# A change to a kernel

A Trainium2 kernel in Tile. Each change is traced through the code before it is run; then its result is given, and at the end why.

## The inputs

From the reference program:

~~~python
D_MODEL = 1024
BATCH = 1
SEQ = 1024
DEPTH = 1
MEM_LEN = 256
EPS = 1e-6
GLA_HEADS = 4
GLA_DK = 64
GLA_DV = 128
GLA_RANK = 16
GLA_TAU = 16.0
GLA_CHUNK = 64
SWA_HEADS = 8
SWA_KV_HEADS = 2
SWA_DH = 64
WINDOW = 128
REL_BUCKETS = 32
REL_MAX_DIST = 128
CROSS_HEADS = 4
CROSS_DH = D_MODEL // CROSS_HEADS
D_FF = 2816
CONV_WIDTH = 3
GLA_KW = GLA_HEADS * GLA_DK
GLA_VW = GLA_HEADS * GLA_DV
SWA_QW = SWA_HEADS * SWA_DH
SWA_KVW = SWA_KV_HEADS * SWA_DH
D_MIX = GLA_VW + SWA_QW
IN_SPLITS = (GLA_KW, GLA_KW, GLA_VW, GLA_VW, GLA_RANK, SWA_QW, SWA_KVW, SWA_KVW)
D_IN = 2320
kernel_name = "hybrid_gla_swa_parallel_heads"
_drawn_inputs = setup_inputs
def setup_inputs(seed: int = 0) -> dict:
    key = jax.random.key(seed)
    ks = jax.random.split(key, 24)
    f32 = jnp.float32
    def nrm(k, shape, scale):
        return jax.random.normal(k, shape, f32) * scale
    def gain(k, shape):
        return 1.0 + 0.02 * jax.random.normal(k, shape, f32)
    return {
        "x": nrm(ks[0], (BATCH, SEQ, D_MODEL), 1.0),
        "mem": nrm(ks[1], (BATCH, MEM_LEN, D_MODEL), 1.0),
        "norm_mix": gain(ks[2], (DEPTH, D_MODEL)),
        "w_in": nrm(ks[3], (DEPTH, D_MODEL, D_IN), D_MODEL ** -0.5),
        "w_alpha": nrm(ks[4], (DEPTH, GLA_RANK, GLA_KW), GLA_RANK ** -0.5),
        "b_alpha": nrm(ks[5], (DEPTH, GLA_KW), 0.1),
        "gla_gain": gain(ks[6], (DEPTH, GLA_DV)),
        "rel_bias": nrm(ks[7], (REL_BUCKETS, SWA_HEADS), 0.5),
        "sinks": nrm(ks[8], (DEPTH, SWA_HEADS), 0.5),
        "w_out": nrm(ks[9], (DEPTH, D_MIX, D_MODEL), D_MIX ** -0.5),
        "norm_cross": gain(ks[10], (DEPTH, D_MODEL)),
        "norm_mem": gain(ks[11], (DEPTH, D_MODEL)),
        "w_q_c": nrm(ks[12], (DEPTH, D_MODEL, D_MODEL), D_MODEL ** -0.5),
        "w_k_c": nrm(ks[13], (DEPTH, D_MODEL, D_MODEL), D_MODEL ** -0.5),
        "w_v_c": nrm(ks[14], (DEPTH, D_MODEL, D_MODEL), D_MODEL ** -0.5),
        "w_o_c": nrm(ks[15], (DEPTH, D_MODEL, D_MODEL), D_MODEL ** -0.5),
        "norm_ffn": gain(ks[16], (DEPTH, D_MODEL)),
        "w_up": nrm(ks[17], (DEPTH, D_MODEL, 2 * D_FF), D_MODEL ** -0.5),
        "conv_w": nrm(ks[18], (DEPTH, CONV_WIDTH, 2 * D_FF), CONV_WIDTH ** -0.5),
        "conv_b": nrm(ks[19], (DEPTH, 2 * D_FF), 0.01),
        "w_down": nrm(ks[20], (DEPTH, D_FF, D_MODEL), D_FF ** -0.5),
        "norm_final": gain(ks[21], (D_MODEL,)),
    }
def setup_inputs(seed=0):
    import zlib
    import numpy as np
    out = dict(_drawn_inputs(seed))
    spreads = {}
    factors = {'norm_mix': 3.032,
     'b_alpha': 2.792,
     'gla_gain': 6.208,
     'sinks': 28.939,
     'norm_cross': 8.0,
     'norm_mem': 8.0,
     'norm_ffn': 12.017,
     'conv_b': 24.029,
     'norm_final': 7.523}
    for name, (base, spread) in spreads.items():
        noise = np.random.default_rng([zlib.crc32(name.encode()), seed]).standard_normal(out[name].shape)
        drawn = base * np.exp(spread * noise) if base else spread * noise
        out[name] = __import__('jax').numpy.asarray(drawn.astype(out[name].dtype))
    for name, factor in factors.items():
        out[name] = (out[name] * factor).astype(out[name].dtype)
    return out
~~~

## The kernel

This version passes the check below. Parts that the changes do not touch are left out, as marked.

~~~python
import math
from contextlib import ExitStack, contextmanager
import numpy as np
import concourse.bass as bass
import concourse.tile as tile
from concourse import mybir
from concourse.masks import make_identity
F32 = mybir.dt.float32
F32R = mybir.dt.float32r
BF16 = mybir.dt.bfloat16
I32 = mybir.dt.int32
AF = mybir.ActivationFunctionType
ALU = mybir.AluOpType
PSUM = bass.MemoryType.PSUM
DRAM = bass.MemoryType.DRAM
P = 128
T = 1024
D = 1024
NT = T // P
NK = D // P
MEM = 256
DFF = 2816
NJ = DFF // P
EPS = 1e-6
# ... lines 25 to 31 stand in the diff
    m = np.zeros((BUCKETS + 1, NREL), np.float32)
    for i in range(NREL):
        n = 255 - i
        if not 0 <= n < 128:
            m[BUCKETS, i] = 1.0
# ... lines 37 to 42 left out
class Layer:
    def __init__(self, ctx, tc, a, out):
        self.tc, self.nc, self.a, self.out = tc, tc.nc, a, out
        e = ctx.enter_context
        self.const = e(tc.tile_pool(name="const", bufs=1))
        self.tiny = e(tc.tile_pool(name="tiny", bufs=3))
        self.dram = e(tc.tile_pool(name="dram", bufs=1, space=DRAM))
# ... lines 50 to 54 left out
    def pool(self, name, side="left"):
        with self.tc.tile_pool(name=name, bufs=1, side=side, reuse_waits="tile") as p:
            yield lambda tag, shape=(P, T), dt=F32, bufs=1: p.tile(list(shape), dt, name=self.name(tag), tag=tag,
                                                                  bufs=bufs)
    def wslot(self, s, shape=(P, NK, P)):
        return self.wnew("w", shape, F32R, NW)
    def stage(self, shape=(P, NK, P)):
        return self.wnew("st", shape, F32, 3)
    def small(self, s, shape, dt=F32, bufs=3):
        return self.tiny.tile(list(shape), dt, name=self.name(s), tag=s, bufs=bufs)
    def bc_tile(self, s):
        return self.const.tile([P, T], F32, name=self.name(s), tag="bc", bufs=1)
    @contextmanager
    def banks(self, **roles):
        with self.tc.tile_pool(name=self.name("psum"), bufs=1, space=PSUM, reuse_waits="tile") as self.psum:
            self.roles = roles
            yield
    def bank(self, role):
        return self.psum.tile([P, 512], F32, name=self.name("ps" + role), tag=role, bufs=self.roles[role])
    def split(self, src, hi, lo, gain=None):
        nc = self.nc
        if gain is None:
            nc.scalar.copy(out=hi, in_=src)
            nc.vector.tensor_tensor(out=lo, in0=src, in1=hi.bitcast(F32), op=ALU.subtract)
        else:
            nc.scalar.mul(out=hi, in_=src, mul=gain)
            nc.vector.scalar_tensor_tensor(out=lo, in0=src, scalar=gain, in1=hi.bitcast(F32),
                                           op0=ALU.mult, op1=ALU.subtract)
    def load(self, pieces, shape=(P, NK, P), alloc=None):
        st = self.stage(shape)
        for dst, src in pieces:
            self.nc.sync.dma_start(out=dst(st), in_=src)
        alloc = alloc or self.wslot
        hi, lo = alloc("wh", shape), alloc("wl", shape)
        self.split(st, hi, lo)
        return hi, lo
    def load_cols(self, w, c0):
        src = w.rearrange("(kt p) c -> p kt c", p=P)[:, :, c0:c0 + P]
        return self.load([(lambda t: t, src)])
    def mm3(self, out, lh, ll, rh, rl, start, stop):
        mm = self.nc.tensor.matmul
        mm(out, lhsT=lh, rhs=rh, start=start, stop=False)
        mm(out, lhsT=lh, rhs=rl, start=False, stop=False)
        mm(out, lhsT=ll, rhs=rh, start=False, stop=stop)
    def proj_t(self, w, act, evac, order=range(NK), role="F"):
        hi, lo = w
# ... lines 101 to 108 left out
    def whole(tiles):
        return lambda k, h: tuple(t[:, 512 * h:512 * h + 512] for t in tiles[k])
    def rsqrt(self, dst, ssq, n, width):
        nc = self.nc
        v = self.small("rs_v", [P, 8])[:, :width]
        t = self.small("rs_t", [P, 8])[:, :width]
        y = self.small("rs_y", [P, 8])[:, :width]
        nc.vector.tensor_scalar(out=v, in0=ssq, scalar1=1.0 / n, scalar2=EPS, op0=ALU.mult, op1=ALU.add)
        nc.scalar.activation(out=t, in_=v, func=AF.Ln)
        nc.scalar.activation(out=y, in_=t, func=AF.Exp, scale=-0.5)
        nc.vector.tensor_tensor(out=t, in0=y, in1=y, op=ALU.mult)
        nc.vector.tensor_tensor(out=t, in0=t, in1=v, op=ALU.mult)
        nc.vector.tensor_scalar(out=t, in0=t, scalar1=-0.5, scalar2=1.5, op0=ALU.mult, op1=ALU.add)
        nc.vector.tensor_tensor(out=dst, in0=y, in1=t, op=ALU.mult)
    def sumsq(self, src, acc, n):
        junk = self.const.tile([P, T], BF16, name=self.name("junk"), tag="junk", bufs=1)
        self.nc.scalar.activation(out=junk[:, :n], in_=src, func=AF.Square, accum_out=acc)
    def broadcast_rows(self, cols, bc, halves=(0, 1), role="O"):
        nc = self.nc
        for h in halves:
            ps = self.bank(role)
            for i in range(4):
                nc.tensor.matmul(ps[:, i * P:(i + 1) * P], rhs=self.ident, start=True, stop=True,
                                 lhsT=cols[:, 4 * h + i:4 * h + i + 1].to_broadcast([P, P]))
            nc.scalar.copy(out=bc[:, 512 * h:512 * h + 512], in_=ps)
    def rstd_of_sum(self, sq):
        nc = self.nc
        ps = self.bank("O")
        for i in range(NT):
            nc.tensor.matmul(ps[:, i:i + 1], lhsT=sq[:, i * P:(i + 1) * P], rhs=self.ones[:, 0:1],
                             start=True, stop=True)
        r = self.small("rstd", [P, NT])
        self.rsqrt(r, ps[:, :NT], D, NT)
        return r
    def act_set(self, s, after):
        with self.tc.issue_after(after.ins):
            self.nc.scalar.preload_act_table_set(s)
    def constants(self):
        nc, a, const = self.nc, self.a, self.const
        nc.scalar.preload_act_table_set(EXP_LN)
        self.ident = const.tile([P, P], F32, name="ident")
# ... lines 150 to 152 left out
        rows = [("norm_mem", a["norm_mem"], 8), ("norm_mix", a["norm_mix"], 8), ("norm_cross", a["norm_cross"], 8),
                ("norm_ffn", a["norm_ffn"], 8), ("gla_gain", a["gla_gain"], 1), ("conv_b", a["conv_b"], 44),
                ("cw0", a["conv_w"][:, 0], 44), ("cw1", a["conv_w"][:, 1], 44), ("cw2", a["conv_w"][:, 2], 44)]
        self.vec = const.tile([P, 2 * P], F32, name="vec")
# ... lines 157 to 160 left out
    def vectors(self, group):
        nc, base = self.nc, self.vec_at
        v = self.small("vrows", [P, P], bufs=2)
        at = 0
        for nm, src, n in group:
            nc.scalar.dma_start(out=v[at:at + n, :], in_=src.rearrange("o (n p) -> (o n) p", p=P))
            self.col[nm] = base + at
            at += n
        ps = self.bank("O")
# ... lines 170 to 180 stand in the diff
            nc.gpsimd.memset(m[64:128, 0:64], 0.0)
        nc.gpsimd.affine_select(out=self.mask_cum, in_=self.mask_cum, pattern=[[1, P]], compare_op=ALU.is_ge,
                                fill=0.0, base=0, channel_multiplier=-1)
        nc.gpsimd.affine_select(out=self.mask_rev, in_=self.mask_rev, pattern=[[-1, P]], compare_op=ALU.is_gt,
                                fill=0.0, base=0, channel_multiplier=1)
        nc.vector.tensor_scalar(out=self.mask_att, in0=self.mask_cum, scalar1=16.0, scalar2=None, op0=ALU.mult)
    def v(self, nm, i=0):
        c = self.col[nm] + i
        return self.vec[:, c:c + 1]
    def swa_bias(self, new):
# ... lines 191 to 193 left out
        rel = self.small("rel", [BUCKETS + 1, 8], bufs=1)
        nc.vector.memset(rel[BUCKETS:BUCKETS + 1], NEG)
        nc.scalar.dma_start(out=rel[:BUCKETS], in_=a["rel_bias"])
        ps = self.bank("O")
# ... lines 198 to 200 left out
        line = self.dram.tile([8, NREL], F32, name="line")
# ... lines 202 to 207 left out
        src = skew[:, 127:127 + P * (NREL - 1)].rearrange("h (q i) -> q h i", i=NREL - 1)
# ... lines 209 to 213 left out
        ps = self.bank("O")
# ... lines 215 to 222 left out
    def memory(self, new):
# ... lines 224 to 237 left out
        ssq = self.small("mssq", [P, 2], bufs=1)
# ... lines 239 to 259 left out
        ps = self.bank("O")
# ... lines 261 to 263 left out
        bc = new("mbc", [P, MEM])
        nc.scalar.copy(out=bc, in_=ps[:, :MEM])
        for j in range(NK):
            if j % 2 == 0:
                kt = new("kv", [P, 2, 2, MEM], F32R, 3)
            wh, wl = self.load_cols(a["w_k_c"][0], j * P)
# ... lines 270 to 284 left out
    def prepare_x(self, new):
        nc = self.nc
        ssq = self.small("ssq", [P, NT], bufs=1)
# ... lines 288 to 291 left out
        for h in range(2):
            sl = slice(512 * h, 512 * h + 512)
            for k in range(NK):
# ... lines 295 to 300 left out
                hi, lo = x[k]
# ... lines 302 to 309 left out
    def row_chunk(self, cols, evac, alloc=None):
        n = sum(m for _, m in cols)
        step = 4096 // (4 * n)
        w = self.a["w_in"][0].rearrange("(kt p) c -> p kt c", p=P)
        hs, ls = [], []
        for g in range(0, NK, step):
            m = min(step, NK - g)
            pieces, at = [], 0
            for c0, c in cols:
                pieces.append((lambda t, at=at, c=c: t[:, :, at:at + c], w[:, g:g + m, c0:c0 + c]))
                at += c
            h, l = self.load(pieces, (P, m, n), alloc)
            hs += [h[:, q] for q in range(m)]
            ls += [l[:, q] for q in range(m)]
        for i in range(NT):
            ps = self.bank("F")
            tk = slice(i * P, (i + 1) * P)
            for k, (xh, xl) in enumerate(self.x):
                self.mm3(ps[:, :n], xh[:, tk], xl[:, tk], hs[k], ls[k], k == 0, k == NK - 1)
# ... lines 329 to 335 stand in the diff
            r = self.rstd[:, i:i + 1]
            nc.scalar.mul(out=self.ga[:, i], in_=ps[:, 0:16], mul=r)
            for d, c in ((self.sv, 16), (self.gva, 144)):
                nc.vector.tensor_scalar(out=d[:, i], in0=ps[:, c:c + P], scalar1=r, scalar2=None, op0=ALU.mult)
        self.row_chunk([(1536, 16), (2192, 128), (512, 128)], evac)
    def rows_b(self, new):
        self.gvb = [new("gvb", [P, 2, 384], bufs=4) for _ in range(NT // 2)]
        def evac(i, ps):
            self.nc.vector.tensor_scalar(out=self.gvb[i // 2][:, i % 2], in0=ps[:, :384],
                                         scalar1=self.rstd[:, i:i + 1], scalar2=None, op0=ALU.mult)
        self.row_chunk([(640, 384)], evac, lambda s, sh: new("wg", sh, F32R, 8))
    def gla_v(self, i, h):
        return self.gva[:, i] if h == 0 else self.gvb[i // 2][:, i % 2, P * (h - 1):P * h]
    def rows_r(self, keep):
        nc = self.nc
        self.gr = [keep("gr", [P, 2, 512], bufs=4) for _ in range(NT // 2)]
        for c in range(2):
            def evac(i, ps, c=c):
                nc.scalar.mul(out=self.gr[i // 2][:, i % 2, 256 * c:256 * c + 256], in_=ps[:, :256],
                              mul=self.rstd[:, i:i + 1])
# ... lines 356 to 360 left out
    def cols_in(self, t, w, scale):
        def evac(sl, ps):
            self.nc.vector.scalar_tensor_tensor(out=t[:, sl], in0=ps, scalar=scale, in1=self.rstd_bc[:, sl],
                                                op0=ALU.mult, op1=ALU.mult)
# ... lines 365 to 373 left out
        self.sq = []
# ... lines 375 to 379 left out
    def gla_gates(self, new):
# ... lines 381 to 384 left out
        at = new("att", [17, T])
# ... lines 386 to 392 left out
        for g in range(NT // 2):
# ... lines 394 to 404 left out
            self.la.append(la)
    def gla_decays(self, new):
        nc = self.nc
        self.ke = []
        for g in range(NT // 2):
            pg = self.bank("S")
            for i in range(2):
                nc.tensor.matmul(pg[:, 256 * i:256 * i + 256], lhsT=self.mask_rev, rhs=self.la[g][:, i],
# ... lines 413 to 415 left out
            nc.scalar.activation(out=kf, in_=pg, func=AF.Exp)
            pk = self.bank("S")
            for i in range(2):
                for t in range(2):
                    c = 256 * i + P * t
# ... lines 421 to 427 stand in the diff
                ps = self.bank("S")
                for i in range(4):
                    g = 4 * h + i
                    nc.tensor.matmul(ps[:, i * P:(i + 1) * P], lhsT=self.la[g // 2][:, g % 2, t * P:(t + 1) * P],
                                     rhs=self.mask_cum, start=True, stop=True)
# ... lines 433 to 435 left out
                nc.vector.tensor_copy(out=self.dec[:, t, 8 * h:8 * h + 8],
                                      in_=eb.rearrange("p (n c) -> p n c", c=64)[:, :, 63])
                nc.vector.tensor_tensor(out=self.gq[t][:, sl], in0=self.gq[t][:, sl], in1=eb, op=ALU.mult)
                nc.vector.tensor_tensor(out=self.gk[t][:, sl], in0=self.gk[t][:, sl], in1=en, op=ALU.mult)
    def gla(self, new):
# ... lines 441 to 448 left out
        for i in range(NT):
            tk = slice(i * P, (i + 1) * P)
# ... lines 451 to 476 left out
            with self.tc.manual_schedule(engines={mybir.EngineType.PE}):
                for h in range(4):
# ... lines 479 to 481 left out
                    for c in range(2):
                        c0 = i * P + 64 * c
                        mm(po[p][64 * c:64 * c + 64, t], lhsT=self.gq[t][pr, c0:c0 + 64], rhs=states[c][pr, t],
                           start=False, stop=True)
            ssq = self.small("gssq", [P, 4])
# ... lines 487 to 507 left out
    def swa(self, new):
# ... lines 509 to 511 left out
        for b in range(NT):
# ... lines 513 to 519 left out
            for u in range(2):
# ... lines 521 to 535 left out
                us = slice(4 * u, 4 * u + 4)
# ... lines 537 to 565 left out
    def swa_mix(self):
        for h in range(2):
            for u in range(2):
                hi, lo = self.load([(lambda t: t.rearrange("p t q -> p (t q)"), self.ow_d[u, h])], (P, 2, 512),
                                   lambda s, sh: self.xnew("x", sh, F32R, 16))
                for t in range(2):
                    self.mix[4 + 2 * u + t, h] = (hi[:, t], lo[:, t])
    def mix_out(self, new, hcnew):
        nc, a = self.nc, self.a
        w = a["w_out"][0]
        self.h1_d = self.dram.tile([NK, P, T], F32, name="h1_d")
        self.hc = []
        ss = self.bc_tile("ss")
        for j in range(NK):
            c = slice(j * P, (j + 1) * P)
            pieces = [(lambda t: t[:, 0:4], w[0:512, c].rearrange("(kt p) c -> p kt c", p=P))]
# ... lines 582 to 596 stand in the diff
        if hi is not None:
            self.split(res, hi, lo, gain)
        if first:
            nc.scalar.activation(out=ss, in_=res, func=AF.Square)
        else:
            sq = new("sq", [P, 512], bufs=2)
            nc.scalar.activation(out=sq, in_=res, func=AF.Square)
            nc.vector.tensor_tensor(out=ss, in0=ss, in1=sq, op=ALU.add)
    def cross(self, new, cpnew, o8):
        nc, a = self.nc, self.a
        rs = self.small("rs16", [P, NT], bufs=1)
        nrs = self.small("nrs16", [P, NT], bufs=1)
# ... lines 609 to 621 stand in the diff
                self.proj_t(self.load_cols(a["w_q_c"][0], (2 * h + d) * P), act, evac)
            oc = [o8("o8", bufs=8) for _ in range(2)]
            for n in range(2):
                pth, ptl = new("pt", [P, 2, 512], F32R, 4), new("pt", [P, 2, 512], F32R, 4)
                for g in range(2 * n, 2 * n + 2):
                    ps = self.bank("S").rearrange("p (i k) -> p i k", i=2)
                    for i in range(2):
                        tk = slice((2 * g + i) * P, (2 * g + i + 1) * P)
                        for d in range(2):
                            self.mm3(ps[:, i], q[d][0][:, tk], q[d][1][:, tk], kt[:, 0, d], kt[:, 1, d],
                                     d == 0, d == 1)
                    mx = self.small("cmx", [P, 2])
                    nc.vector.tensor_reduce(out=mx, in_=ps, axis=mybir.AxisListType.X, op=ALU.max)
                    nc.vector.tensor_tensor(out=mx, in0=mx, in1=nrs[:, 2 * g:2 * g + 2], op=ALU.mult)
                    pr = cpnew("cp", [P, 2, MEM], bufs=3)
# ... lines 637 to 641 left out
                    for i in range(2):
                        nc.vector.tensor_scalar(out=pr[:, i], in0=pr[:, i], scalar1=den[:, i:i + 1], scalar2=None,
                                                op0=ALU.mult)
                    pt = self.bank("T").rearrange("p (k q) -> p k q", k=2)
                    for k in range(2):
                        for i in range(2):
                            nc.tensor.transpose(pt[:, k, i * P:(i + 1) * P], pr[:, i, k * P:(k + 1) * P], self.ident)
                    sl = slice(256 * (g % 2), 256 * (g % 2) + 256)
                    self.split(pt, pth[:, :, sl], ptl[:, :, sl])
                for d in range(2):
                    ps = self.bank("O")
                    c = slice(P * d, P * d + P)
                    for k in range(2):
# ... lines 655 to 782 stand in the diff
        product(p6, t2, s2, True)
        tt(out=u2, in0=p6, in1=v1, op=ALU.add)
        product(p1, b21, self.ab[0, 1], False)
        nc.scalar.copy(out=ug[:, t0], in_=p1)
        product(p6, t3, s3, False)
# ... lines 788 to 795 stand in the diff
    def conv(self, u, j, new):
        nc = self.nc
        y = new("uy", bufs=4)
        nc.scalar.activation(out=y, in_=u, func=AF.Identity, scale=self.v("cw2", j), bias=self.v("conv_b", j))
        for s, nm in ((1, "cw1"), (2, "cw0")):
            nc.vector.scalar_tensor_tensor(out=y[:, s:], in0=u[:, :T - s], scalar=self.v(nm, j), in1=y[:, s:],
                                           op0=ALU.mult, op1=ALU.add)
        return y
    def ffn_up(self, j, us, new):
        nc = self.nc
        yg = self.conv(us[0], j, new)
        yv = self.conv(us[1], NJ + j, new)
        last = nc.scalar.activation(out=yg, in_=yg, func=AF.Silu)
# ... lines 809 to 856 stand in the diff
        self.wnew = wstack.enter_context(self.pool("wpool", "right"))
        with self.pool("xpool", "right") as self.xnew:
            with self.banks(F=2, S=4, T=1, O=1):
                self.constants()
                with self.pool("p0") as new:
                    self.memory(new)
                    self.vectors(self.vec_rows[1:2])
                    self.prepare_x(new)
                keep_stack = ExitStack()
# ... lines 866 to 872 stand in the diff
                    self.cols_swa(new)
                    self.swa(new)
                    self.cols_gla(keep)
                    self.rows_r(keep)
                    self.gate_silu()
                p2 = ExitStack()
                new = p2.enter_context(self.pool("p2"))
                self.gla_gates(new)
                self.gla_decays(new)
                self.rows_b(new)
                self.swa_mix()
            with self.banks(S=3, F=4, T=1), keep_stack, p2:
# ... lines 885 to 918 stand in the diff
def build(shapes):
    import concourse.bacc as bacc
    nc = bacc.Bacc("TRN2", target_bir_lowering=False, num_devices=1, dynamic_dma_scratch_size=1024)
    a = {n: nc.dram_tensor(f"in_{n}_dram", s, F32, kind="ExternalInput").ap() for n, s in shapes.items()}
    out = nc.dram_tensor("out_0_dram", (1, T, D), F32, kind="ExternalOutput").ap()
    with tile.TileContext(nc) as tc, ExitStack() as ctx:
        Layer(ctx, tc, a, out).run()
    return nc
def kernel(**inputs):
# ... lines 928 to 930 left out
    nc = build({n: v.shape for n, v in arrays.items()})
    r = run_bass_kernel_spmd(nc, [{f"in_{n}_dram": v for n, v in arrays.items()}], core_ids=[0])
    return r.results[0]["out_0_dram"]
~~~

## The check

Each version is built for the chip and then run in the instruction-level simulator with its race detector on. The run must end, and the outputs must be finite and agree with the reference within bounds. A version can fail by a data race, a semaphore race, a deadlock, NaN or inf, wrong values, a read of memory that it has not written, or a refusal by the build. The simulator fills memory that was never written with NaN and refuses most reads of bytes that still belong to an earlier tile. Tile gives a tile its slot at its first write; tiles of one tag take their slots in the order in which the code first writes them, while other ready work may be reordered; a deadlock over slots is found when the kernel is built.

## Change 1, to the kernel above

~~~diff
--- before.py
+++ after.py
@@ -25,7 +25,7 @@
 BUCKETS = 32
 NREL = 383
 NW = 6
-NPLAIN = 2
+NPLAIN = 3
 EXP_LN = "natural_log_exp_and_others"
 NEG = -1e30
 def rel_onehot():
@@ -170,11 +170,11 @@
         nc.tensor.transpose(ps[:, :at], v[:at, :], self.ident[:at, :at])
         nc.vector.tensor_copy(out=self.vec[:, base:base + at], in_=ps[:, :at])
         self.vec_at += at
-    def masks(self):
+    def masks(self, keep):
         nc, const = self.nc, self.const
-        self.mask_cum = const.tile([P, P], F32, name="mask_cum")
-        self.mask_rev = const.tile([P, P], F32, name="mask_rev")
-        self.mask_att = const.tile([P, P], I32, name="mask_att")
+        self.mask_cum = keep("mask_cum", [P, P], F32)
+        self.mask_rev = keep("mask_rev", [P, P], F32)
+        self.mask_att = keep("mask_att", [P, P], I32)
         for m in (self.mask_cum, self.mask_rev):
             nc.gpsimd.memset(m, 1.0 / 16)
             nc.gpsimd.memset(m[0:64, 64:128], 0.0)
@@ -329,7 +329,7 @@
             evac(i, ps)
     def rows_a(self, keep, new):
         nc = self.nc
-        self.ga = self.const.tile([P, NT, 16], F32, name="ga")
+        self.ga = keep("ga", [P, NT, 16])
         self.sv = new("sv", [P, NT, P])
         self.gva = keep("gva", [P, NT, P])
         def evac(i, ps):
@@ -421,7 +421,7 @@
                     nc.tensor.transpose(pk[:, c:c + P], self.gk[t][:, (2 * g + i) * P:(2 * g + i + 1) * P], self.ident)
             nc.vector.tensor_tensor(out=kf, in0=pk, in1=kf, op=ALU.mult)
             self.ke.append(ke)
-        self.dec = self.const.tile([P, 2, 16], F32, name="dec")
+        self.dec = new("dec", [P, 2, 16])
         for h in range(2):
             sl = slice(512 * h, 512 * h + 512)
             for t in range(2):
@@ -582,15 +582,25 @@
             for g in range(2):
                 pieces.append((lambda t, g=g: t[64 * g:64 * g + 64, 4:8],
                                w[512 + 256 * g:768 + 256 * g, c].rearrange("(kt p) c -> p kt c", p=64)))
-            hi, lo = hcnew("hc", dt=F32R, bufs=16), hcnew("hc", dt=F32R, bufs=16)
-            self.hc.append((hi, lo))
-            def evac(sl, ps, j=j, hi=hi, lo=lo):
+            if j % 2 == 0:
+                self.hc.append(self.act_pair(hcnew))
+            def evac(sl, ps, j=j):
                 res = new("res", [P, 512], bufs=3)
                 nc.sync.dma_start(out=res, in_=self.xt_d[j, :, sl])
-                self.add_residual(ps, res, ss[:, sl], j == 0, hi[:, sl], lo[:, sl], self.v("norm_cross", j), new)
+                hi, lo = self.hc[j // 2][sl.start // 512]
+                self.add_residual(ps, res, ss[:, sl], j == 0, hi[:, j % 2], lo[:, j % 2], self.v("norm_cross", j), new)
                 nc.gpsimd.dma_start(out=self.h1_d[j, :, sl], in_=res)
             self.proj_t(self.load(pieces), lambda k, h: self.mix[k, h], evac, order=(4, 5, 6, 7, 0, 1, 2, 3))
         self.rc = self.rstd_of_sum(ss)
+    @staticmethod
+    def act_pair(new):
+        return [Layer.act_part(new, h) for h in range(2)]
+    @staticmethod
+    def act_part(new, h):
+        return tuple(new(f"act{h}", [P, 2, 512], F32R, 8) for _ in range(2))
+    @staticmethod
+    def paired(acts):
+        return lambda k, h: tuple(t[:, k % 2] for t in acts[k // 2][h])
     def add_residual(self, ps, res, ss, first, hi, lo, gain, new):
         nc = self.nc
         nc.vector.tensor_tensor(out=res, in0=ps, in1=res, op=ALU.add)
@@ -609,13 +619,13 @@
         nc.vector.tensor_scalar(out=rs, in0=self.rc, scalar1=1.0 / 16, scalar2=None, op0=ALU.mult)
         nc.vector.tensor_scalar(out=nrs, in0=self.rc, scalar1=-1.0 / 16, scalar2=None, op0=ALU.mult)
         self.oc = []
-        act = self.whole(self.hc)
+        act = self.paired(self.hc)
         for h in range(4):
+            q = [(new("q", dt=F32R, bufs=8), new("q", dt=F32R, bufs=8)) for _ in range(2)]
             kt = new("kv", [P, 2, 2, MEM], F32R, 4)
             vm = new("kv", [P, 2, 2, MEM], F32R, 4)
             nc.sync.dma_start(out=kt.bitcast(F32).rearrange("p s d m -> p (s d m)"), in_=self.k_d[h])
             nc.sync.dma_start(out=vm.bitcast(F32).rearrange("p s d m -> p (s d m)"), in_=self.v_d[h])
-            q = [(new("q", dt=F32R, bufs=8), new("q", dt=F32R, bufs=8)) for _ in range(2)]
             for d in range(2):
                 def evac(sl, ps, d=d):
                     self.split(ps, q[d][0][:, sl], q[d][1][:, sl])
@@ -655,128 +665,118 @@
                         self.mm3(ps, vm[:, 0, k, c], vm[:, 1, k, c], pth[:, k], ptl[:, k], k == 0, k == 1)
                     nc.scalar.copy(out=oc[d][:, 512 * n:512 * n + 512], in_=ps)
             self.oc += oc
-    def cross_out(self, new, sqnew, o8):
+    def cross_out(self, new, sqnew, o8, hcnew):
         nc, a = self.nc, self.a
         sp = []
-        for t in self.oc:
-            hi, lo = new("oc", dt=F32R, bufs=16), new("oc", dt=F32R, bufs=16)
+        for t, (tag, bufs) in zip(self.oc, [("q", 8)] * 4 + [("kv", 4)] * 2 + [("pt", 4)] * 2):
+            hi, lo = new(tag, dt=F32R, bufs=bufs), new(tag, dt=F32R, bufs=bufs)
             self.split(t, hi, lo)
             sp.append((hi, lo))
         self.h2 = []
+        self.u = []
+        self.h2_d = self.dram.tile([NT, P, T], F32, name="h2_d")
         ss = self.bc_tile("ss")
         for j in range(NK):
             h1 = o8("o8", bufs=8)
             nc.sync.dma_start(out=h1, in_=self.h1_d[j])
+            if j % 2 == 0:
+                self.u.append(self.act_pair(hcnew))
             def evac(sl, ps, j=j, h1=h1):
-                self.add_residual(ps, h1[:, sl], ss[:, sl], j == 0, None, None, None, sqnew)
+                hi, lo = self.u[j // 2][sl.start // 512]
+                self.add_residual(ps, h1[:, sl], ss[:, sl], j == 0, hi[:, j % 2], lo[:, j % 2], self.v("norm_ffn", j),
+                                  sqnew)
             self.proj_t(self.load_cols(a["w_o_c"][0], j * P), self.whole(sp), evac)
             self.h2.append(h1)
-        self.rf = self.rstd_of_sum(ss)
-    def ffn_rows(self, new):
-        nc = self.nc
-        self.h2_d = self.dram.tile([NT, P, T], F32, name="h2_d")
-        for i in range(NT):
             for g in range(2):
                 ps = self.bank("T")
-                for j in range(4):
-                    nc.tensor.transpose(ps[:, j * P:(j + 1) * P], self.h2[4 * g + j][:, i * P:(i + 1) * P], self.ident)
-                t = new("s", [P, 512], bufs=3)
-                if g:
-                    nc.vector.tensor_copy(out=t, in_=ps)
-                else:
-                    nc.scalar.copy(out=t, in_=ps)
-                nc.gpsimd.dma_start(out=self.h2_d[i, :, 512 * g:512 * g + 512], in_=t)
+                for i in range(4):
+                    nc.tensor.transpose(ps[:, i * P:(i + 1) * P], h1[:, (4 * g + i) * P:(4 * g + i + 1) * P], self.ident)
+                t = sqnew("h2r", [P, 4, P], bufs=2)
+                nc.scalar.copy(out=t, in_=ps)
+                nc.gpsimd.dma_start(out=self.h2_d[4 * g:4 * g + 4, :, j * P:(j + 1) * P].rearrange("i p c -> p i c"),
+                                    in_=t)
+        self.rf = self.rstd_of_sum(ss)
     def ffn_norm(self, anew):
-        nc = self.nc
-        bc = self.bc_tile("rbf")
-        self.broadcast_rows(self.rf, bc, role="T")
         self.ab = {}
-        for h in range(2):
+        for h, kh in ((1, 0), (1, 1), (0, 0), (0, 1)):
             sl = slice(512 * h, 512 * h + 512)
-            for kh in range(2):
-                blk = anew("a", [P, 4, 512], F32R, 14), anew("a", [P, 4, 512], F32R, 14)
-                self.ab[h, kh] = blk
-                for q in range(4):
-                    k = 4 * kh + q
-                    x = self.h2[k][:, sl]
-                    nc.vector.scalar_tensor_tensor(out=x, in0=x, scalar=self.v("norm_ffn", k), in1=bc[:, sl],
-                                                   op0=ALU.mult, op1=ALU.mult)
-                    self.split(x, blk[0][:, q], blk[1][:, q])
-    def ffn_sums(self, anew, new):
-        nc = self.nc
-        s = [None] * 4
+            blk = None
+            if (h, kh) != (1, 0):
+                blk = anew("a", [P, 4, 512], F32R, 6), anew("a", [P, 4, 512], F32R, 6)
+                self.ab[h, kh] = [(blk[0][:, q], blk[1][:, q]) for q in range(4)]
+            for q in range(4):
+                k = 4 * kh + q
+                x = self.h2[k][:, sl]
+                self.nc.vector.scalar_tensor_tensor(out=x, in0=x, scalar=self.v("norm_ffn", k), in1=self.bc[:, sl],
+                                                    op0=ALU.mult, op1=ALU.mult)
+                if blk:
+                    self.split(x, *self.ab[h, kh][q])
+    def ffn_sums(self):
+        tt = self.nc.vector.tensor_tensor
         t0, t1 = slice(0, 512), slice(512, 1024)
-        for n in (2, 0, 1, 3):
-            s[n] = anew("a", [P, 4, 512], F32R, 14), anew("a", [P, 4, 512], F32R, 14)
+        self.s = [[] for _ in range(4)]
         for q in range(4):
             x0, x1 = self.h2[q], self.h2[4 + q]
-            def put(n, t):
-                self.split(t, s[n][0][:, q], s[n][1][:, q])
-            t = new("s", [P, 512], bufs=3)
-            nc.vector.tensor_tensor(out=t, in0=x0[:, t0], in1=x0[:, t1], op=ALU.subtract)
-            put(2, t)
-            t = new("s", [P, 512], bufs=3)
-            nc.vector.tensor_tensor(out=t, in0=x0[:, t1], in1=x1[:, t1], op=ALU.add)
-            put(0, t)
-            t2 = new("s", [P, 512], bufs=3)
-            nc.vector.tensor_tensor(out=t2, in0=t, in1=x0[:, t0], op=ALU.subtract)
-            put(1, t2)
-            t = new("s", [P, 512], bufs=3)
-            nc.vector.tensor_tensor(out=t, in0=x1[:, t0], in1=t2, op=ALU.subtract)
-            put(3, t)
-        self.s = s
-    def up_plain(self, j, new, wnew, xnew):
-        nc = self.nc
-        src = self.a["w_up"][0].rearrange("(kt p) c -> p kt c", p=P)
-        us = []
-        for c0 in (j * P, DFF + j * P):
-            st = xnew("x4", [P, NK, P], F32, 1)
-            nc.sync.dma_start(out=st, in_=src[:, :, c0:c0 + P])
-            wh, wl = wnew("w4", [P, NK, P], F32R, 9), wnew("w4", [P, NK, P], F32R, 9)
-            self.split(st, wh, wl)
-            u = new("uy", bufs=4)
-            for h in range(2):
-                ps = self.bank("U")
+            tt(out=x1[:, t1], in0=x0[:, t1], in1=x1[:, t1], op=ALU.add)
+            tt(out=x0[:, t1], in0=x0[:, t0], in1=x0[:, t1], op=ALU.subtract)
+            tt(out=x0[:, t0], in0=x1[:, t1], in1=x0[:, t0], op=ALU.subtract)
+            tt(out=x1[:, t0], in0=x1[:, t0], in1=x0[:, t0], op=ALU.subtract)
+            for n, t in enumerate((x1[:, t1], x0[:, t0], x0[:, t1], x1[:, t0])):
+                self.s[n].append(t)
+    def ffn_split_sums(self, hcnew, which):
+        for n, half in which:
+            parts = [self.act_part(hcnew, half) for _ in range(2)]
+            dst = [(t[0][:, q], t[1][:, q]) for t in parts for q in range(2)]
+            for src, (hi, lo) in zip(self.s[n - 1], dst):
+                self.split(src, hi, lo)
+            self.s[n - 1] = dst
+    def plain_weights(self, j):
+        return [self.load_cols(self.a["w_up"][0], c0) for c0 in (j * P, DFF + j * P)]
+    def up_plain(self, w, new):
+        act = self.paired(self.u)
+        us = [new("uy", bufs=4) for _ in range(2)]
+        for h in range(2):
+            for (wh, wl), u, role in zip(w, us, "FS"):
+                ps = self.bank(role)
                 for k in range(NK):
-                    xh, xl = self.ab[h, k // 4]
-                    self.mm3(ps, wh[:, k], wl[:, k], xh[:, k % 4], xl[:, k % 4], k == 0, k == NK - 1)
-                dst = u[:, 512 * h:512 * h + 512]
-                if h:
-                    nc.vector.tensor_copy(out=dst, in_=ps)
-                else:
-                    nc.scalar.copy(out=dst, in_=ps)
-            us.append(u)
+                    self.mm3(ps, wh[:, k], wl[:, k], *act(k, h), k == 0, k == NK - 1)
+                sl = slice(512 * h, 512 * h + 512)
+                self.nc.vector.tensor_tensor(out=u[:, sl], in0=ps, in1=self.bc[:, sl], op=ALU.mult)
         return us
-    def up_winograd(self, j, new, wnew, xnew):
+    def up_weights(self, j, wnew):
         nc = self.nc
         tt = nc.vector.tensor_tensor
         src = self.a["w_up"][0].rearrange("(kt p) c -> p kt c", p=P)
-        x, y = xnew("x", [P, 16, P], F32, 2), xnew("y", [P, 16, P], F32, 1)
-        g, v = slice(j * P, (j + 1) * P), slice(DFF + j * P, DFF + (j + 1) * P)
-        nc.sync.dma_start(out=x[:, 0:4], in_=src[:, 0:4, g])
-        nc.sync.dma_start(out=x[:, 4:12], in_=src[:, :, v])
-        nc.sync.dma_start(out=x[:, 12:16], in_=src[:, 4:8, g])
-        tt(out=y[:, 0:8], in0=x[:, 4:12], in1=x[:, 0:8], op=ALU.subtract)
-        tt(out=y[:, 8:12], in0=x[:, 8:12], in1=y[:, 0:4], op=ALU.subtract)
-        tt(out=y[:, 12:16], in0=x[:, 12:16], in1=y[:, 8:12], op=ALU.subtract)
-        def parts(t, tag, bufs, pool=wnew):
-            n = t.shape[1]
-            hi, lo = pool(tag, [P, n, P], F32R, bufs), pool(tag, [P, n, P], F32R, bufs)
+        g, v = self.stage(), self.stage()
+        nc.sync.dma_start(out=g, in_=src[:, :, j * P:(j + 1) * P])
+        nc.sync.dma_start(out=v, in_=src[:, :, DFF + j * P:DFF + (j + 1) * P])
+        def parts(t, slot):
+            hi, lo = slot(), slot()
             self.split(t, hi, lo)
-            return [(hi[:, c:c + 4], lo[:, c:c + 4]) for c in range(0, n, 4)]
-        b11, = parts(x[:, 0:4], "w2", 3, xnew)
-        t2, t4 = parts(y[:, 8:16], "w4", 9)
-        b22, b21 = parts(x[:, 8:16], "w4", 9)
-        t1, t3 = parts(y[:, 0:8], "w4", 9)
+            return [(hi[:, c:c + 4], lo[:, c:c + 4]) for c in range(0, t.shape[1], 4)]
+        lo4, hi4 = slice(0, 4), slice(4, 8)
+        b11, b21 = parts(g, lambda: self.wslot("w"))
+        b22, = parts(v[:, hi4], lambda: wnew("w2", [P, 4, P], F32R, 4))
+        tt(out=g[:, lo4], in0=v[:, lo4], in1=g[:, lo4], op=ALU.subtract)
+        tt(out=v[:, lo4], in0=v[:, hi4], in1=v[:, lo4], op=ALU.subtract)
+        tt(out=v[:, hi4], in0=v[:, hi4], in1=g[:, lo4], op=ALU.subtract)
+        tt(out=g[:, hi4], in0=g[:, hi4], in1=v[:, hi4], op=ALU.subtract)
+        t3, t2 = parts(v, lambda: wnew("wx", [P, NK, P], F32R, 2))
+        t1, t4 = parts(g, lambda: self.wslot("w"))
+        return b11, b21, b22, t1, t2, t3, t4
+    def up_winograd(self, j, weights, new, xnew):
+        nc = self.nc
+        tt = nc.vector.tensor_tensor
+        b11, b21, b22, t1, t2, t3, t4 = weights
         s1, s2, s3, s4 = self.s
         def product(ps, b, a, first):
             for q in range(4):
                 for n, (l, r) in enumerate(((0, 0), (0, 1), (1, 0))):
-                    nc.tensor.matmul(ps, lhsT=b[l][:, q], rhs=a[r][:, q], start=first and q == 0 and n == 0,
+                    nc.tensor.matmul(ps, lhsT=b[l][:, q], rhs=a[q][r], start=first and q == 0 and n == 0,
                                      stop=first and q == 3 and n == 2, skip_group_check=not first)
         ug, uv = new("uy", bufs=4), new("uy", bufs=4)
         v1, u2, u3 = (xnew("c", [P, 512], bufs=4) for _ in range(3))
-        p1, p6, p5 = (self.bank("U") for _ in range(3))
+        p1, p6, p5 = (self.bank("FS"[j % 2]) for _ in range(3))
         t0, t1s = slice(0, 512), slice(512, 1024)
         product(p1, b11, self.ab[0, 0], True)
         nc.scalar.copy(out=v1, in_=p1)
@@ -788,8 +788,8 @@
         tt(out=u3, in0=p6, in1=v1, op=ALU.add)
         product(p5, t1, s1, True)
         tt(out=uv[:, t1s], in0=p5, in1=u3, op=ALU.add)
-        product(p6, t4, self.ab[1, 1], False)
-        tt(out=ug[:, t1s], in0=p6, in1=v1, op=ALU.add)
+        product(p1, t4, self.ab[1, 1], True)
+        tt(out=ug[:, t1s], in0=p1, in1=u3, op=ALU.add)
         product(p5, b22, s4, False)
         tt(out=uv[:, t0], in0=p5, in1=u2, op=ALU.add)
         return ug, uv
@@ -809,48 +809,52 @@
         nc.vector.tensor_tensor(out=yg, in0=yg, in1=yv, op=ALU.mult)
         nc.gpsimd.dma_start(out=self.g_d[j], in_=yg)
         return last
-    def ffn_down(self, new):
+    def ffn_down(self, hcnew):
         nc, a = self.nc, self.a
         nfin = self.bc_tile("nfin")
         nc.sync.dma_start(out=nfin, in_=a["norm_final"].rearrange("(o d) -> o d", o=1).to_broadcast([P, D]))
-        tail = 4
         def operands(h, k):
-            gs, ws = new("gs", [P, 512], bufs=3), new("ws", bufs=3)
-            nc.sync.dma_start(out=gs, in_=self.g_d[k, :, 512 * h:512 * h + 512])
-            nc.sync.dma_start(out=ws, in_=a["w_down"][0, k * P:(k + 1) * P, :])
-            g = new("g", [P, 512], F32R, 14), new("g", [P, 512], F32R, 14)
-            w = new("wd", dt=F32R, bufs=14), new("wd", dt=F32R, bufs=14)
+            gs = hcnew("act1", [P, 2, 512], F32, 8)
+            nc.sync.dma_start(out=gs, in_=self.g_d[k:k + 2, :, 512 * h:512 * h + 512].rearrange("k p t -> p k t"))
+            g = self.act_part(hcnew, 0)
             self.split(gs, *g)
-            self.split(ws, *w)
+            w = [self.load([(lambda t: t, a["w_down"][0, (k + q) * P:(k + q + 1) * P, :])], (P, T)) for q in range(2)]
             return g, w
         for h in range(2):
-            ps = [[self.bank("D") for _ in range(2)] for _ in range(4)]
-            def step(i, k, ops):
-                (gh, gl), (wh, wl) = ops
-                tk = slice(i * P, (i + 1) * P)
+            roles = iter("TOSSSFFF")
+            ps = [[self.bank(next(roles)) for _ in range(2)] for _ in range(4)]
+            def step(i, n, q, k, ops):
+                (gh, gl), w = ops
+                tk, sl = slice(i * P, (i + 1) * P), slice(512 * n, 512 * n + 512)
+                self.mm3(ps[i][n], gh[:, q, tk], gl[:, q, tk], w[q][0][:, sl], w[q][1][:, sl],
+                         k + q == 0, k + q == NJ - 1)
+            for k in range(0, NJ - 2, 2):
+                ops = operands(h, k)
+                for q in range(2):
+                    for i in range(4):
+                        for n in range(2):
+                            step(i, n, q, k, ops)
+            ops = operands(h, NJ - 2)
+            for i in range(4):
+                t = 4 * h + i
+                row = hcnew("act1", (P, T), F32, 8)
+                nc.sync.dma_start(out=row, in_=self.h2_d[t])
+                acc = self.small("facc", [P, 2])
                 for n in range(2):
-                    sl = slice(512 * n, 512 * n + 512)
-                    self.mm3(ps[i][n], gh[:, tk], gl[:, tk], wh[:, sl], wl[:, sl], k == 0, k == NJ - 1)
-            for k in range(NJ - tail):
-                ops = operands(h, k)
-                for i in range(4):
-                    step(i, k, ops)
-            ops = [operands(h, k) for k in range(NJ - tail, NJ)]
-            for i in range(4):
-                for q in range(tail):
-                    step(i, NJ - tail + q, ops[q])
-                row = new("row", bufs=4)
-                nc.sync.dma_start(out=row, in_=self.h2_d[4 * h + i])
-                for n in range(2):
+                    for q in range(2):
+                        step(i, n, q, NJ - 2, ops)
                     sl = slice(512 * n, 512 * n + 512)
                     nc.vector.tensor_tensor(out=row[:, sl], in0=ps[i][n], in1=row[:, sl], op=ALU.add)
-                acc = self.small("facc", [P, 1])
-                self.sumsq(row, acc, T)
+                    self.sumsq(row[:, sl], acc[:, n:n + 1], 512)
+                    nc.vector.tensor_tensor(out=row[:, sl], in0=row[:, sl], in1=nfin[:, sl], op=ALU.mult)
+                ssq = self.small("fssq", [P, 1])
+                nc.vector.tensor_tensor(out=ssq, in0=acc[:, 0:1], in1=acc[:, 1:2], op=ALU.add)
                 r = self.small("frs", [P, 1])
-                self.rsqrt(r, acc, D, 1)
-                nc.vector.scalar_tensor_tensor(out=row, in0=row, scalar=r, in1=nfin, op0=ALU.mult, op1=ALU.mult)
-                t = 4 * h + i
-                nc.sync.dma_start(out=self.out[0, t * P:(t + 1) * P, :], in_=row)
+                self.rsqrt(r, ssq, D, 1)
+                nc.scalar.mul(out=row[:, :512], in_=row[:, :512], mul=r)
+                nc.sync.dma_start(out=self.out[0, t * P:(t + 1) * P, :512], in_=row[:, :512])
+                nc.vector.tensor_scalar(out=row[:, 512:], in0=row[:, 512:], scalar1=r, scalar2=None, op0=ALU.mult)
+                nc.scalar.dma_start(out=self.out[0, t * P:(t + 1) * P, 512:], in_=row[:, 512:])
     def run(self):
         self.mix = {}
         wstack = ExitStack()
@@ -866,7 +870,7 @@
                 keep = keep_stack.enter_context(self.pool("keep"))
                 self.vectors(self.vec_rows[2:7])
                 self.vectors(self.vec_rows[7:])
-                self.masks()
+                self.masks(keep)
                 with self.pool("p1") as new:
                     self.swa_bias(new)
                     self.rows_a(keep, new)
@@ -885,34 +889,43 @@
                 self.gla(new)
             late = ExitStack()
             late.enter_context(self.banks(F=3, S=3, T=1, O=1))
-            o8s = ExitStack()
+            hcs, o8s = ExitStack(), ExitStack()
+            hcnew = hcs.enter_context(self.pool("hc"))
             o8 = o8s.enter_context(self.pool("o8"))
-            hc = ExitStack()
-            hcnew = hc.enter_context(self.pool("hc"))
             with self.pool("p3") as new:
                 self.mix_out(new, hcnew)
+        self.g_d = self.dram.tile([NJ, P, T], F32, name="g_d")
         with late:
-            with self.pool("p4", "right") as new, self.pool("cp") as cpnew:
-                self.cross(new, cpnew, o8)
-            hc.close()
-            with self.pool("p5") as new, self.pool("sq") as sqnew:
-                self.cross_out(new, sqnew, o8)
-            wstack.close()
-        self.g_d = self.dram.tile([NJ, P, T], F32, name="g_d")
-        with self.banks(T=2, U=6):
-            with self.pool("a", "right") as anew, self.pool("uw", "right") as wnew, self.pool("u", "right") as new:
-                with o8s, self.pool("st") as st:
-                    self.ffn_rows(st)
+            with self.pool("p4", "right") as new:
+                with self.pool("cp") as cpnew:
+                    self.cross(new, cpnew, o8)
+                with self.pool("sq") as sqnew:
+                    self.cross_out(new, sqnew, o8, hcnew)
+            with self.pool("a", "right") as anew, self.pool("u", "right") as new, \
+                    self.pool("wx", "right") as wnew:
+                with o8s:
+                    self.bc = self.bc_tile("rbf")
+                    self.broadcast_rows(self.rf, self.bc, role="T")
+                    us = self.up_plain(self.plain_weights(0), new)
                     self.ffn_norm(anew)
-                    for j in range(NPLAIN):
-                        silu = self.ffn_up(j, self.up_plain(j, new, wnew, st), new)
-                    self.ffn_sums(anew, st)
+                    for j in range(1, NPLAIN):
+                        weights = self.plain_weights(j)
+                        if j == 1:
+                            self.ffn_sums()
+                        silu = self.ffn_up(j - 1, us, new)
+                        us = self.up_plain(weights, new)
+                    self.ffn_split_sums(hcnew, ((2, 0), (1, 0)))
+                    weights = self.up_weights(NPLAIN, wnew)
+                    self.ffn_split_sums(hcnew, ((3, 1), (4, 1)))
+                    silu = self.ffn_up(NPLAIN - 1, us, new)
                 with self.pool("xy") as xnew:
                     for j in range(NPLAIN, NJ):
-                        silu = self.ffn_up(j, self.up_winograd(j, new, wnew, xnew), new)
-        self.act_set(EXP_LN, silu)
-        with self.pool("d") as new, self.banks(D=8):
-            self.ffn_down(new)
+                        if j > NPLAIN:
+                            weights = self.up_weights(j, wnew)
+                        silu = self.ffn_up(j, self.up_winograd(j, weights, new, xnew), new)
+            self.act_set(EXP_LN, silu)
+            with wstack, hcs:
+                self.ffn_down(hcnew)
 _INS = ["x", "mem", "norm_mix", "w_in", "w_alpha", "b_alpha", "gla_gain", "rel_bias", "sinks", "w_out",
         "norm_cross", "norm_mem", "w_q_c", "w_k_c", "w_v_c", "w_o_c", "norm_ffn", "w_up", "conv_w", "conv_b",
         "w_down", "norm_final"]
~~~

### Trace

1. Hunks, in order.
   - `NPLAIN` goes from 2 to 3.
   - `masks`, `ga` and `dec` move from `const` to `keep` and p2.
   - `mix_out` writes `act0`/`act1` tiles of [P,2,512], 8 slots each.
   - `cross` reads them through `paired`, and the `q` calls move up.
   - `cross_out` reuses tags `q`, `kv`, `pt`, writes `self.u`, and transposes each `h1` through bank T into `h2_d`.
   - `ffn_norm` and `ffn_sums` work in place on `h2`; `ffn_split_sums` splits the sums into `act` tiles.
   - `up_plain` and `up_winograd` use roles F and S; `up_weights` works in place on stage tiles.
   - `ffn_down` runs in `act0`, `act1`, `w`, `st` and all eight late banks.
   - `run` reorders the pools.

2. Moved constants: are they alive at every read? `keep` is entered before `self.masks(keep)` and closes after the block holding `self.gla(new)`. `ga` is read in `gla_gates`, inside that span. `dec` is written in `gla_decays` and used by `gla`, both inside p2. The memsets and `affine_select` still write the masks first.

3. `act` tiles in `mix_out`. At j=0 `act_pair` makes hi and lo for each half; j=1 uses `hi[:, 1]` of the same tiles. Four pairs give 4 x 2 = 8 tiles per tag, matching 8 slots. `paired` returns `t[:, k % 2]` of `acts[k // 2][h]`, the same index that the evac wrote, so k=7, h=1 reads pair 3, column 1. The reads agree with the writes.

4. `cross_out` slots. `sp` needs eight pairs: four in `q` (8 tiles, 8 slots), two in `kv` (4, 4), two in `pt` (4, 4). Each slot is 4096 B: [P,1024], [P,2,2,256] and [P,2,512] fp32 are equal. Could `h1` wait for ever on `o8`? The eight `oc` tiles fill it, but all eight splits precede the first `h1` load and release them. `self.u` needs the slots of `self.hc`, last read by the q projections, also earlier. Every wait points backwards in the code.

5. `h2_d` rows. For j and g, four transposes put tokens of block 4g+i on partitions and channels of j along the row, and the DMA writes `h2_d[4 * g:4 * g + 4, :, j * P:(j + 1) * P]`, seen as p i c. All eight j and both g cover the tensor. `ffn_norm` overwrites `h1` later, and Tile orders that behind the transposes, so `h2_d` keeps the unnormalised residual. The copy `nc.scalar.copy(out=t, in_=ps)` takes 512 elements per partition from a [P,512] view to a [P,4,128] view. Both are dense with equal counts, so the element order is the same; whether the builder wants equal ranks is not shown.

6. `up_plain`. `self.u` holds residual times `norm_ffn` in hi/lo form, without rstd. The projection is linear, so `in1=self.bc[:, sl]` on the output supplies rstd per token. `bc` is one slot: the sum `ss` is consumed by `rstd_of_sum` before `rbf` is written, and `nfin` follows the last use of `rbf`. F and S hold three banks each; one of each is taken per half. The multiply has one PSUM input, which VectorE may take.

7. Sums in place. Let A11 be x0[t0], A21 x0[t1], A12 x1[t0], A22 x1[t1]. The four lines give x1[t1]=A21+A22=s1, x0[t1]=A11-A21=s3, x0[t0]=s1-A11=s2, x1[t0]=A12-s2=s4. The old `put` calls defined exactly these, and the enumeration appends s1, s2, s3, s4. A11, A12 and A22 are split into `self.ab` beforehand: three blocks, six `a` tiles, six slots. A21 needs only scaling, since no product reads `ab[1, 0]`.

8. Weights in place. b11 and b21 are split from g, b22 from v's upper half. Then g.lo=v.lo-g.lo=t1, v.lo=v.hi-v.lo=t3, v.hi=v.hi-t1=t2, g.hi=g.hi-t2=t4. `t3, t2 = parts(v…)` and `t1, t4 = parts(g…)` match the halves. In the old layout y[0:4] was t1, y[4:8] t3, y[8:12] t2 and y[12:16] t4, the same formulas.

9. Products. Old: p6 gathered t2s2+t3s3+t4A22 and v1 was added. New: u3 already holds t2s2+t3s3+v1, and p1 is restarted with t4A22, then `in0=p1, in1=u3`. The values agree. The restart follows `nc.scalar.copy(out=ug[:, t0], in_=p1)`, a read that Tile orders first. The Trainium skill's PSUM page says that a first matmul clears the bits of its whole bank. p1, p6 and p5 are separate banks, so no open group loses bits. Three banks of one role are taken per j, with j=3 on S and j=4 on F.

10. Slots in the FFN. `w` has 6: plain_weights takes 4 and the next four need tiles whose matmuls come earlier. `up_weights` takes 4 of `w`, 2 of `wx`, 2 of 4 `w2`, and 2 of 3 stages. `uy` has 4: us takes 2, conv 2, and the next u waits for the earlier conv. `ffn_split_sums` fills 8 `act0` with s2, s1 and 8 `act1` with s3, s4 after `up_plain(2)`, the last reader of `self.u`, and both calls stand inside `with o8s`, where their sources live. No cycle appears.

11. `ffn_down`. k runs 0, 2, …, 18, then 20. Start holds at k+q=0 and stop at 21. "TOSSSFFF" asks for T1, O1, S3, F3, exactly the late banks. For h=1 each bank waits on the row addition of h=0, earlier in code. The sum of squares of each half is taken before the multiply by `nfin`, the halves are added, and both output halves get r. Rows and gs share `act1` at 4096 B. `wstack` and `hcs` are still open.

12. Space at the widest point, `with o8s`: hc 65536, o8 32768, w and st 24576+12288, a 49152, uy 16384, w2 and wx 8192+8192, total 217088. At the same point the old version had a 114688, w4 36864, uy 16384, o8 32768, s and x4 10240, total 210944. Growth at this point is 6144 B, less 2176 B moved out of `const`, plus about 96 B for `fssq`: about 4064 net. Printed constants are ident 512, vec 1024, junk 2048 and bc 4096, or 7680; `ones` and some small tags are unseen, perhaps 3 KiB in all. That is about 222 KiB. The SBUF page gives 224 KiB active less a descriptor carveout of 16 KiB, but this build asks for `dynamic_dma_scratch_size=1024`, and the old version, near 218 KiB at the same point by the same count, builds beyond 208. Against 223 KiB it fits narrowly; the exact total cannot be formed.

13. The algebra, lifetimes, banks and slots close. The riskiest new access is the overwriting of `h2` halves in place while splits, sums and transposes still need them; Tile's ordering of those reads closes it, with the values of step 7. The tight SBUF total is the main remaining doubt, a build refusal if it tips over, followed by the copy between differently shaped views. The forecast is a pass.

Verdict before the run: it passes the check (chance of passing: 73 in 100).

### Result

The version passed the check.

## Why change 1 passed

A near version deadlocked:

~~~text
DeadlockException: Deadlock detected!
Tile nfin1598_9772 (needed by I-9773, InstDMACopy from kernel.py::814) is waiting for a slot of tag 'bc' of pool 'const' (bufs=1); all of that tag's slots are held by rbf1151_6703.
Tile uy1184_7014 (needed by I-7015, InstActivation from kernel.py::798) is waiting for a slot of tag 'uy' of pool 'u' (bufs=4); all of that tag's slots are held by uy1160_6728, uy1161_6729, uy1178_6892, uy1179_6893.
Tile psS1234_7247 (needed by I-7262, InstMatmult from kernel.py::774) is waiting for a slot of tag 'S' of pool 'psum740' (bufs=3); all of that tag's slots are held by psS1195_7065, psS1197_7117, psS1233_7246.
[cut]
~~~

From that version to this one (the hunks that bear on the fault; 4 others are left out):

~~~diff
--- before.py
+++ after.py
@@ -731,7 +731,8 @@
                 self.split(src, hi, lo)
             self.s[n - 1] = dst
-    def up_plain(self, j, new):
+    def plain_weights(self, j):
+        return [self.load_cols(self.a["w_up"][0], c0) for c0 in (j * P, DFF + j * P)]
+    def up_plain(self, w, new):
         act = self.paired(self.u)
-        w = [self.load_cols(self.a["w_up"][0], c0) for c0 in (j * P, DFF + j * P)]
         us = [new("uy", bufs=4) for _ in range(2)]
         for h in range(2):
@@ -893,25 +897,26 @@
         self.g_d = self.dram.tile([NJ, P, T], F32, name="g_d")
         with late:
-            with self.pool("p4", "right") as new, self.pool("cp") as cpnew:
-                self.cross(new, cpnew, o8)
-            with self.pool("sq") as sqnew, self.pool("p5") as new:
-                self.cross_out(new, sqnew, o8, hcnew)
-            with hcs, self.pool("a", "right") as anew, self.pool("u", "right") as new, \
+            with self.pool("p4", "right") as new:
+                with self.pool("cp") as cpnew:
+                    self.cross(new, cpnew, o8)
+                with self.pool("sq") as sqnew:
+                    self.cross_out(new, sqnew, o8, hcnew)
+            with self.pool("a", "right") as anew, self.pool("u", "right") as new, \
                     self.pool("wx", "right") as wnew:
                 with o8s:
                     self.bc = self.bc_tile("rbf")
                     self.broadcast_rows(self.rf, self.bc, role="T")
-                    us = [self.up_plain(0, new)]
+                    us = self.up_plain(self.plain_weights(0), new)
                     self.ffn_norm(anew)
-                    us.append(self.up_plain(1, new))
-                    self.ffn_sums()
-                    silu = self.ffn_up(0, us[0], new)
-                    for j in range(2, NPLAIN):
-                        us.append(self.up_plain(j, new))
-                        silu = self.ffn_up(j - 1, us[j - 1], new)
+                    for j in range(1, NPLAIN):
+                        weights = self.plain_weights(j)
+                        if j == 1:
+                            self.ffn_sums()
+                        silu = self.ffn_up(j - 1, us, new)
+                        us = self.up_plain(weights, new)
                     self.ffn_split_sums(hcnew, ((2, 0), (1, 0)))
                     weights = self.up_weights(NPLAIN, wnew)
                     self.ffn_split_sums(hcnew, ((3, 1), (4, 1)))
-                    silu = self.ffn_up(NPLAIN - 1, us[-1], new)
+                    silu = self.ffn_up(NPLAIN - 1, us, new)
                 with self.pool("xy") as xnew:
                     for j in range(NPLAIN, NJ):
~~~

The place most likely to break is the four-slot `uy` tag. `up_plain` writes two `uy` tiles and `conv` writes one more per call, while still reading its `u`. In the near version `us = [self.up_plain(0, new)]` and `us.append(self.up_plain(1, new))` both ran before `self.ffn_up(0, us[0], new)`. Tiles of one tag are first written in code order, so four unconvolved tiles held every slot. The first `conv` needed a fifth slot, but only `conv` itself could release a tile of `us[0]`.

The message shows this: `uy1184_7014`, wanted by an InstActivation, waits on `uy1160_6728`, `uy1161_6729`, `uy1178_6892` and `uy1179_6893`. The `nfin`/`rbf` wait and the `S` wait are likely consequences.

In the passing version `silu = self.ffn_up(j - 1, us, new)` stands before `us = self.up_plain(weights, new)`. Two inputs plus two conv outputs make four. The next inputs take the slots that the earlier convs release, and the next conv outputs take those freed once the multiply has read `yv` and the store of `yg` is done. Splitting off `plain_weights` still lets the next weights be loaded ahead of `ffn_up`. The rule (four slots, first writes in code order) comes from the code and Tile's stated slot order; the message confirms it.

The trace in hindsight. Step 10 decided it: "us takes 2, conv 2, and the next u waits for the earlier conv" is the count that separates this version from the deadlocked one, though the loop was not walked trip by trip. For the point `with o8s`, step 12's figures recount: 217088 against 210944 bytes, net growth 4064. Its total rests on unseen constants ("perhaps 3 KiB"), and step 5 left the copy between differently shaped views open. The pass settles both doubts for the build and the simulator. Chip behaviour was not run.

To carry over. When a change hoists a producer ahead of the previous trip's consumer, count the live tiles of their shared tag, including the consumer's own outputs, against `bufs` in first-write order.
